# Last expert turn of each pass: weight loads unrolled and partly split in halves, PE waits per half, and an earlier scatter

A Trainium2 kernel in raw Bass, reviewed for correctness before it was run.

## The reference

~~~python
import math
import jax
import jax.numpy as jnp
from jax import lax
import numpy as np
D_MODEL = 1024
BATCH = 1
SEQ = 256
DEPTH = 1
HEAD_DIM = 64
DIFF_WIDTH = D_MODEL // 2
DIFF_V_DIM = 2 * HEAD_DIM
N_DIFF_HEADS = DIFF_WIDTH // DIFF_V_DIM
MOBA_WIDTH = D_MODEL - DIFF_WIDTH
N_MOBA_HEADS = MOBA_WIDTH // HEAD_DIM
MIX_WIDTH = DIFF_WIDTH + MOBA_WIDTH
DQ_COLS = N_DIFF_HEADS * 2 * HEAD_DIM
DK_COLS = N_DIFF_HEADS * 2 * HEAD_DIM
DV_COLS = N_DIFF_HEADS * DIFF_V_DIM
MQ_COLS = N_MOBA_HEADS * HEAD_DIM
MK_COLS = N_MOBA_HEADS * HEAD_DIM
MV_COLS = N_MOBA_HEADS * HEAD_DIM
IN_WIDTH = DQ_COLS + DK_COLS + DV_COLS + MQ_COLS + MK_COLS + MV_COLS
Q_BLOCK = 128
MOBA_Q_BLOCK = 64
MOBA_BLOCK = 256
MOBA_TOPK = 3
N_BUCKETS = 32
MAX_DISTANCE = 128
N_BIAS_HEADS = N_DIFF_HEADS + N_MOBA_HEADS
N_GROUPS = 4
EXPERTS_PER_GROUP = 8
N_EXPERTS = N_GROUPS * EXPERTS_PER_GROUP
EXPERT_TOPK = 2
EXPERT_FF = D_MODEL // 2
EPS = 1e-6
NEG = -1e30
kernel_name = "hymba_diff_moba_hmoe_block"
def rmsnorm(x, gain):
    xf = x.astype(jnp.float32)
    y = xf * lax.rsqrt(jnp.mean(xf * xf, axis=-1, keepdims=True) + EPS)
    return (y * gain.astype(jnp.float32)).astype(x.dtype)
def rel_bucket(dist):
    n = jnp.maximum(dist, 0)
    max_exact = N_BUCKETS // 2
    nf = jnp.maximum(n, 1).astype(jnp.float32)
    large = max_exact + (jnp.log(nf / max_exact) / math.log(MAX_DISTANCE / max_exact)
                         * (N_BUCKETS - max_exact)).astype(jnp.int32)
    large = jnp.minimum(large, N_BUCKETS - 1)
    return jnp.where(n < max_exact, n, large)
def diff_attention(q, k, v, lam, bias_table):
    b, h, _, s, dh = q.shape
    nqb = s // Q_BLOCK
    qb = q.reshape(b, h, 2, nqb, Q_BLOCK, dh).transpose(3, 0, 1, 2, 4, 5)
    k_pos = jnp.arange(s)
    scale = dh ** -0.5
    def block(args):
        qi, i = args
        q_pos = i * Q_BLOCK + jnp.arange(Q_BLOCK)
        dist = q_pos[:, None] - k_pos[None, :]
        bias = jnp.moveaxis(bias_table[rel_bucket(dist)], -1, 0).astype(jnp.float32)
        sc = jnp.einsum('bhmqd,bhmkd->bhmqk', qi, k).astype(jnp.float32) * scale
        sc = sc + bias[None, :, None]
        sc = jnp.where(dist >= 0, sc, NEG)
        p = jax.nn.softmax(sc, axis=-1)
        a = p[:, :, 0] - lam * p[:, :, 1]
        return jnp.einsum('bhqk,bhkd->bhqd', a.astype(v.dtype), v)
    out = lax.map(block, (qb, jnp.arange(nqb)))
    return out.transpose(1, 2, 0, 3, 4).reshape(b, h, s, v.shape[-1])
def moba_attention(q, k, v, bias_table):
    b, h, s, dh = q.shape
    nkb = -(-s // MOBA_BLOCK)
    s_pad = nkb * MOBA_BLOCK
    pad = ((0, 0), (0, 0), (0, s_pad - s), (0, 0))
    k_p = jnp.pad(k, pad)
    v_p = jnp.pad(v, pad)
    kb = k_p.reshape(b, h, nkb, MOBA_BLOCK, dh)
    vb = v_p.reshape(b, h, nkb, MOBA_BLOCK, dh)
    k_mean = jnp.mean(kb.astype(jnp.float32), axis=3)
    topk = min(MOBA_TOPK, nkb)
    nqb = s // MOBA_Q_BLOCK
    qb = q.reshape(b, h, nqb, MOBA_Q_BLOCK, dh).transpose(2, 0, 1, 3, 4)
    blk_pos = jnp.arange(MOBA_BLOCK)
    tab_t = bias_table.T.astype(jnp.float32)
    h_idx = jnp.arange(h)[None, :, None, None, None]
    scale = dh ** -0.5
    gather = jax.vmap(jax.vmap(lambda blocks, idx: blocks[idx]))
    def block(args):
        qi, i = args
        q_pos = i * MOBA_Q_BLOCK + jnp.arange(MOBA_Q_BLOCK)
        own = (i * MOBA_Q_BLOCK) // MOBA_BLOCK
        g = jnp.einsum('bhqd,bhnd->bhqn', qi.astype(jnp.float32), k_mean)
        g = jnp.where(jnp.arange(nkb) < own, g, -jnp.inf)
        _, sel = lax.top_k(g, topk)
        valid = sel < own
        ks = gather(kb, sel)
        vs = gather(vb, sel)
        kpos_sel = sel[..., None] * MOBA_BLOCK + blk_pos
        dist_sel = q_pos[None, None, :, None, None] - kpos_sel
        s_sel = jnp.einsum('bhqd,bhqjkd->bhqjk', qi, ks).astype(jnp.float32) * scale
        s_sel = s_sel + tab_t[h_idx, rel_bucket(dist_sel)]
        s_sel = jnp.where(valid[..., None], s_sel, NEG)
        k_own = lax.dynamic_slice_in_dim(k_p, own * MOBA_BLOCK, MOBA_BLOCK, axis=2)
        v_own = lax.dynamic_slice_in_dim(v_p, own * MOBA_BLOCK, MOBA_BLOCK, axis=2)
        dist_own = q_pos[:, None] - (own * MOBA_BLOCK + blk_pos)[None, :]
        bias_own = jnp.moveaxis(bias_table[rel_bucket(dist_own)], -1, 0).astype(jnp.float32)
        s_own = jnp.einsum('bhqd,bhkd->bhqk', qi, k_own).astype(jnp.float32) * scale
        s_own = jnp.where(dist_own >= 0, s_own + bias_own[None], NEG)
        n_sel = topk * MOBA_BLOCK
        sc = jnp.concatenate([s_sel.reshape(b, h, MOBA_Q_BLOCK, n_sel), s_own], axis=-1)
        p = jax.nn.softmax(sc, axis=-1).astype(v.dtype)
        p_sel = p[..., :n_sel].reshape(b, h, MOBA_Q_BLOCK, topk, MOBA_BLOCK)
        p_own = p[..., n_sel:]
        return (jnp.einsum('bhqjk,bhqjkd->bhqd', p_sel, vs)
                + jnp.einsum('bhqk,bhkd->bhqd', p_own, v_own))
    out = lax.map(block, (qb, jnp.arange(nqb)))
    return out.transpose(1, 2, 0, 3, 4).reshape(b, h, s, dh)
def token_mixer(h, w_in, lq1, lk1, lq2, lk2, head_gain, w_out, rel_bias, lambda_init):
    b, s, _ = h.shape
    proj = h @ w_in
    splits = np.cumsum([DQ_COLS, DK_COLS, DV_COLS, MQ_COLS, MK_COLS]).tolist()
    dq, dk, dv, mq, mk, mv = jnp.split(proj, splits, axis=-1)
    dq = dq.reshape(b, s, N_DIFF_HEADS, 2, HEAD_DIM).transpose(0, 2, 3, 1, 4)
    dk = dk.reshape(b, s, N_DIFF_HEADS, 2, HEAD_DIM).transpose(0, 2, 3, 1, 4)
    dv = dv.reshape(b, s, N_DIFF_HEADS, DIFF_V_DIM).transpose(0, 2, 1, 3)
    mq = mq.reshape(b, s, N_MOBA_HEADS, HEAD_DIM).transpose(0, 2, 1, 3)
    mk = mk.reshape(b, s, N_MOBA_HEADS, HEAD_DIM).transpose(0, 2, 1, 3)
    mv = mv.reshape(b, s, N_MOBA_HEADS, HEAD_DIM).transpose(0, 2, 1, 3)
    lam = (jnp.exp(jnp.sum(lq1.astype(jnp.float32) * lk1.astype(jnp.float32)))
           - jnp.exp(jnp.sum(lq2.astype(jnp.float32) * lk2.astype(jnp.float32)))
           + lambda_init)
    y_diff = diff_attention(dq, dk, dv, lam, rel_bias[:, :N_DIFF_HEADS])
    y_diff = rmsnorm(y_diff, head_gain) * (1.0 - lambda_init)
    y_moba = moba_attention(mq, mk, mv, rel_bias[:, N_DIFF_HEADS:])
    y = jnp.concatenate([y_diff.transpose(0, 2, 1, 3).reshape(b, s, DIFF_WIDTH),
                         y_moba.transpose(0, 2, 1, 3).reshape(b, s, MOBA_WIDTH)], axis=-1)
    return y @ w_out
def hier_moe(h, w_group, b_group, w_expert, b_expert, w_gate, w_up, w_down):
    n = h.shape[0]
    rows = jnp.arange(n)
    gl = (h @ w_group + b_group).astype(jnp.float32)
    gp = jax.nn.softmax(gl, axis=-1)
    g_idx = jnp.argmax(gl, axis=-1)
    g_w = gp[rows, g_idx]
    el = (h @ w_expert + b_expert).astype(jnp.float32).reshape(n, N_GROUPS, EXPERTS_PER_GROUP)
    ep = jax.nn.softmax(el[rows, g_idx], axis=-1)
    tv, ti = lax.top_k(ep, EXPERT_TOPK)
    tv = tv / jnp.sum(tv, axis=-1, keepdims=True)
    wts = g_w[:, None] * tv
    e_idx = g_idx[:, None] * EXPERTS_PER_GROUP + ti
    gates = jnp.sum(jax.nn.one_hot(e_idx, N_EXPERTS, dtype=jnp.float32) * wts[..., None], axis=1)
    gates = gates.astype(h.dtype)
    def expert(acc, prm):
        wg, wu, wd, gt = prm
        hid = jax.nn.silu(h @ wg) * (h @ wu)
        return acc + gt[:, None] * (hid @ wd), None
    out, _ = lax.scan(expert, jnp.zeros_like(h), (w_gate, w_up, w_down, gates.T))
    return out
def setup_inputs(seed: int = 0) -> dict:
    key = jax.random.key(seed)
    ks = jax.random.split(key, 24)
    f32 = jnp.float32
    nrm = lambda k, shape, s: jax.random.normal(k, shape, f32) * s
    gain = lambda k, shape: 1.0 + 0.05 * jax.random.normal(k, shape, f32)
    d = D_MODEL
    return {
        "x": nrm(ks[0], (BATCH, SEQ, d), 1.0),
        "c": nrm(ks[1], (BATCH, d), 1.0),
        "w_ada": nrm(ks[2], (DEPTH, d, 6 * d), 0.5 * d ** -0.5),
        "b_ada": nrm(ks[3], (DEPTH, 6 * d), 0.01),
        "pre_mix_gain": gain(ks[4], (DEPTH, d)),
        "post_mix_gain": gain(ks[5], (DEPTH, d)),
        "pre_ffn_gain": gain(ks[6], (DEPTH, d)),
        "post_ffn_gain": gain(ks[7], (DEPTH, d)),
        "w_in": nrm(ks[8], (DEPTH, d, IN_WIDTH), d ** -0.5),
        "lambda_q1": nrm(ks[9], (DEPTH, HEAD_DIM), 0.1),
        "lambda_k1": nrm(ks[10], (DEPTH, HEAD_DIM), 0.1),
        "lambda_q2": nrm(ks[11], (DEPTH, HEAD_DIM), 0.1),
        "lambda_k2": nrm(ks[12], (DEPTH, HEAD_DIM), 0.1),
        "diff_head_gain": gain(ks[13], (DEPTH, DIFF_V_DIM)),
        "w_out": nrm(ks[14], (DEPTH, MIX_WIDTH, d), MIX_WIDTH ** -0.5),
        "rel_bias": nrm(ks[15], (N_BUCKETS, N_BIAS_HEADS), 0.5),
        "w_group": nrm(ks[16], (DEPTH, d, N_GROUPS), d ** -0.5),
        "b_group": nrm(ks[17], (DEPTH, N_GROUPS), 0.01),
        "w_expert": nrm(ks[18], (DEPTH, d, N_EXPERTS), d ** -0.5),
        "b_expert": nrm(ks[19], (DEPTH, N_EXPERTS), 0.01),
        "w_gate": nrm(ks[20], (DEPTH, N_EXPERTS, d, EXPERT_FF), d ** -0.5),
        "w_up": nrm(ks[21], (DEPTH, N_EXPERTS, d, EXPERT_FF), d ** -0.5),
        "w_down": nrm(ks[22], (DEPTH, N_EXPERTS, EXPERT_FF, d), EXPERT_FF ** -0.5),
    }
def reference(x, c, w_ada, b_ada, pre_mix_gain, post_mix_gain, pre_ffn_gain, post_ffn_gain,
              w_in, lambda_q1, lambda_k1, lambda_q2, lambda_k2, diff_head_gain, w_out,
              rel_bias, w_group, b_group, w_expert, b_expert, w_gate, w_up, w_down):
    b, s, d = x.shape
    for l in range(DEPTH):
        lambda_init = 0.8 - 0.6 * math.exp(-0.3 * l)
        mod = jax.nn.silu(c) @ w_ada[l] + b_ada[l]
        sh1, sc1, g1, sh2, sc2, g2 = jnp.split(mod, 6, axis=-1)
        h = rmsnorm(x, pre_mix_gain[l]) * (1.0 + sc1[:, None]) + sh1[:, None]
        y = token_mixer(h, w_in[l], lambda_q1[l], lambda_k1[l], lambda_q2[l], lambda_k2[l],
                        diff_head_gain[l], w_out[l], rel_bias, lambda_init)
        x = x + g1[:, None] * rmsnorm(y, post_mix_gain[l])
        h = rmsnorm(x, pre_ffn_gain[l]) * (1.0 + sc2[:, None]) + sh2[:, None]
        y = hier_moe(h.reshape(b * s, d), w_group[l], b_group[l], w_expert[l], b_expert[l],
                     w_gate[l], w_up[l], w_down[l]).reshape(b, s, d)
        x = x + g2[:, None] * rmsnorm(y, post_ffn_gain[l])
    return x
_drawn_inputs = setup_inputs
def setup_inputs(seed=0):
    import zlib
    import numpy as np
    out = dict(_drawn_inputs(seed))
    spreads = {}
    factors = {'post_ffn_gain': 4.15,
     'lambda_q1': 8.0,
     'lambda_k1': 2.767,
     'b_group': 3.262,
     'b_expert': 2.959}
    for name, (base, spread) in spreads.items():
        noise = np.random.default_rng([zlib.crc32(name.encode()), seed]).standard_normal(out[name].shape)
        drawn = base * np.exp(spread * noise) if base else spread * noise
        out[name] = jnp.asarray(drawn.astype(out[name].dtype))
    for name, factor in factors.items():
        out[name] = (out[name] * factor).astype(out[name].dtype)
    return out
~~~

## The kernel before

This version passed the check below.

Parts that the change does not touch are left out, as marked.

~~~python
import math
from contextlib import ExitStack
import concourse.bass as bass
from concourse import mybir
P = 128
SEQ, D = 256, 1024
TT = SEQ // P
DC = D // P
HEAD = 64
N_DIFF, N_MOBA = 4, 8
N_BIAS = N_DIFF + N_MOBA
PAIRS = N_DIFF + N_MOBA // 2
N_BUCKETS, MAX_DISTANCE = 32, 128
N_GROUPS, PER_GROUP = 4, 8
N_EXPERTS = N_GROUPS * PER_GROUP
FF = D // 2
FC = FF // P
EPS, NEG = 1e-6, -1e30
LAMBDA_INIT = 0.8 - 0.6 * math.exp(-0.3 * 0)
UW = 2048
RING = 12
AHEAD = 2
IN_FLIGHT = 3
HALF = 512
UPE = 6
UPT = 2 * UPE
SLOTS = 64
PASSES = SEQ // SLOTS
TURNS = N_EXPERTS // 2
LAST_TWO = TURNS // 2 - 1
ONEHOTS = 2 * TT + 1
SPARES = (8, 9, 10, 11)
def prologue_units():
    halves = [[("first", part, 2 * half + j) for part in (1, 0) for j in range(2)]
              + [("win", b, half) for b in range(2)] for half in range(2)]
    units = halves[0] + halves[1]
    ada2 = [("ada", a, k) for a in (1, 2) for k in range(DC)]
    between = (3, 2, 3, 8)
    for b in range(2, 6):
        units += [("win", b, 0), ("win", b, 1)]
        units += ada2[:between[b - 2]]
        ada2 = ada2[between[b - 2]:]
    return units + [("wout", u, 0) for u in (2, 3, 0, 1)]
UNITS = prologue_units()
BASE = len(UNITS)
UNIT_AT = {u: n for n, u in enumerate(UNITS)}
ADA_ORDER = [u for u in UNITS if u[0] == "ada"]
def slot_of(n):
    return n % RING
def uses_of(n):
    return n // RING + 1
def buckets():
# ... lines 53 to 59 left out
    for d in range(SEQ):
        if out and out[-1][2] == bucket(d):
            out[-1][1] = d
        else:
            out.append([d, d, bucket(d)])
    return out
def build(nc, x, c, w_ada, b_ada, pre_mix_gain, post_mix_gain, pre_ffn_gain, post_ffn_gain, w_in,
# ... lines 67 to 69 left out
    ALU, ACT, AX = mybir.AluOpType, mybir.ActivationFunctionType, mybir.AxisListType
    ctx = ExitStack()
    with ctx:
        def sb(name, shape, dt=f32, at=ctx):
            return at.enter_context(nc.sbuf_tensor(name, shape, dt))
        def sem(name):
            return ctx.enter_context(nc.semaphore(name))
        W = [sb(f"W{slot}", [P, UW]) for slot in range(RING)]
        X = sb("X", [P, TT, D])
# ... lines 79 to 83 left out
        slot_no = sb("slot_no", [P, 2 * TT * SLOTS])
        num32 = sb("num32", [P, TT, N_EXPERTS])
        gcols = sb("gcols", [P, DC])
        scol = sb("scol", [P, DC])
# ... lines 88 to 91 left out
        hgain = sb("hgain", [P, 1])
        wr = sb("wr", [P, DC, N_GROUPS + N_EXPERTS])
        brow = sb("brow", [1, N_GROUPS + N_EXPERTS])
        LE = N_EXPERTS + 1
        PG = sb("PG", [P, LE, 4, TT])
        posm = PG[:, :, 0, :].rearrange("p e t -> p t e")
        def gates(part):
            return PG[:, 0:N_EXPERTS, 1 + part, :].rearrange("p e t -> p t e")
        cur = sb("cur", [P, 2, 2, TT])
        cur16 = sb("cur16", [P, 2, 2, 3, TT], bf16)
        gate16 = sb("gate16", [P, TT, N_EXPERTS], bf16)
        maxcnt = sb("maxcnt", [1, 1], i32)
        rt = sb("rt", [P, 10, TT, N_EXPERTS])
        logits = sb("logits", [P, TT, N_GROUPS + N_EXPERTS])
        before16 = sb("before16", [P, P], bf16)
        ones16 = sb("ones16", [P, P], bf16)
        m16 = sb("m16", [P, TT, N_EXPERTS], bf16)
        early = ExitStack()
        toe = sb("toe", [P, N_BIAS, SEQ], at=early)
        S = sb("S", [P, 2, 2, 3 * P], at=early)
        PT = sb("PT", [P, 2, 3 * P], at=early)
# ... lines 113 to 118 left out
        MOD = sb("MOD", [P, 6 * D], at=early)
# ... lines 120 to 125 left out
        V = [sb(f"V{n}", [P, UW]) for n in range(len(SPARES))]
        H3 = sb("H3", [P, 3, TT, D], bf16)
        GU = sb("GU", [P, 2 * FF])
        XT = sb("XT", [P, DC, 2 * SLOTS])
        SG = sb("SG", [P, FC, 2 * SLOTS])
        HT = sb("HT", [P, FC, 2 * SLOTS])
        YH = sb("YH", [P, D], f32r)
        YL = sb("YL", [P, D], f32r)
        OH = sb("OH", [P, 2, TT, 2 * SLOTS], bf16)
        ST = sb("ST", [P, 2, SEQ], f32r)
        gcol = sb("gcol", [P, 2])
        junk = W[0][:, 0:D]
        PS = ctx.enter_context(nc.psum_tensor("PS", [P, 8, 512], f32))
        OUT = PS[:, 0:4, :].rearrange("p (t n) f -> p t (n f)", t=TT)
        ACC = PS[:, 4:8, :].rearrange("p (t n) f -> p t (n f)", t=TT)
        line_dram = nc.dram_tensor("line_dram", [N_BIAS, 3 * P], f32).ap()
        unit_in = [sem(f"unit_in{s}") for s in range(RING)]
        spare_in = {u: sem(f"spare_in{u}") for u in SPARES}
        ada_used, first_used, win_used = sem("ada_used"), sem("first_used"), sem("win_used")
        first_in = {n: sem(f"first_in{n}") for n, unit in enumerate(UNITS) if unit[0] == "first"}
        bank_zero = sem("bank_zero")
        c_mm, gain_mm, gcol_ready, scale_mm, scale_ready, shift_mm, shift_ready, hT_act, hT_dve = (
# ... lines 148 to 151 left out
            sem(n) for n in ("c_in", "ada_b_in", "ada_b_rest", "pre_gain_in", "gain_in", "tab_in", "lam_in"))
        router_in, hgain_in, line_out, toe_in = (sem(n) for n in ("router_in", "hgain_in", "line_out", "toe_in"))
        mod_zero, rest_zero, consts, table_set, pool_step = (sem(n) for n in ("mod_zero", "rest_zero", "consts", "table_set", "pool_step"))
        c_silu, mod_mm, mod_row = (sem(n) for n in ("c_silu", "mod_mm", "mod_row"))
        stat_sq, stat_std, stat_inv = sem("stat_sq"), sem("stat_std"), sem("stat_inv")
        h_ready, hT_mm, hT_ready = sem("h_ready"), sem("hT_mm"), sem("hT_ready")
        proj_ready, lam_sum, lam_exp, lam_ready = (sem(n) for n in ("proj_ready", "lam_sum", "lam_exp", "lam_ready"))
        score_mm, score_read, negmax, exp_ready, prob_ready = (sem(n) for n in ("score_mm", "score_read", "negmax", "exp_ready", "prob_ready"))
        pt_mm, pt_ready, pv_mm, y_ready = (sem(n) for n in ("pt_mm", "pt_ready", "pv_mm", "y_ready"))
        sq_mm, rms_ready, inv_rms, diag_ready, rms_mm, ydiff_ready = (
            sem(n) for n in ("sq_mm", "rms_ready", "inv_rms", "diag_ready", "rms_mm", "ydiff_ready"))
        out_mm, x2_ready, logit_mm, dve_step = (sem(n) for n in ("out_mm", "x2_ready", "logit_mm", "dve_step"))
        group_sub, group_exp, pair_sub, pair_exp = (sem(n) for n in ("group_sub", "group_exp", "pair_sub", "pair_exp"))
        gate_turned = sem("gate_turned")
        out_half, y_sq, y_sum, h_half = sem("out_half"), sem("y_sq"), sem("y_sum"), sem("h_half")
        first_onehot, gates_ready, pg_filled = (sem(n) for n in ("first_onehot", "gates_ready", "pg_filled"))
        routed, pos_mm, placed = (sem(n) for n in ("routed", "pos_mm", "placed"))
        unit_used = [sem("even_used"), sem("odd_used")]
        onehot_ready, prep_mm, gather_mm, scatT_ready, xt_act, xt_dve = (
            sem(n) for n in ("onehot_ready", "prep_mm", "gather_mm", "scatT_ready", "xt_act", "xt_dve"))
        gu_read, gt_mm, silu_ready, hid_ready = (sem(n) for n in ("gu_read", "gt_mm", "silu_ready", "hid_ready"))
        zero_ready, part_ready, rest_ready, h3_ready = (
            sem(n) for n in ("zero_ready", "part_ready", "rest_ready", "h3_ready"))
        yh_ready, yl_ready, scat_mm = sem("yh_ready"), sem("yl_ready"), sem("scat_mm")
        gu_half, yh_half, yl_half = sem("gu_half"), sem("yh_half"), sem("yl_half")
        down_half = [sem("even_down_half"), sem("odd_down_half")]
        cur_ready, pass_shift, final_row, stored = sem("cur_ready"), sem("pass_shift"), sem("final_row"), sem("stored")
        final_scaled = sem("final_scaled")
        gained, warm = sem("gained"), sem("warm")
        block = ctx.enter_context(nc.Block())
        def projection_bank(b, half):
            return 4 + half if b == 1 else half
        def value_bank(g):
            return 6 + g % 2 if g < N_DIFF else 6
        def output_chunk(g):
            return g if g < N_DIFF else 4 + g
        ON_TENSOR = (2, 3, 6, 7)
        FIRST_DONE = {(1, 0): 2, (1, 1): 4, (0, 0): 8, (0, 1): 13, (1, 2): 17, (1, 3): 21, (0, 2): 25, (0, 3): 30}
        def by_twos(eng, two):
            two(0)
            with eng.Fori(1, LAST_TWO) as i:
                two(i)
            two(LAST_TWO)
        def spread_columns(v):
            return v.rearrange("p e (t o) -> p t e o", o=1).to_broadcast([P, TT, 2, SLOTS])
        def most_tokens(eng):
            eng.wait_ge(placed, 1)
            return eng.value_load(maxcnt[0:1, 0:1], min_val=0, max_val=SEQ)
        def more_passes(eng, most, one_pass, p=1):
            with eng.If(most > SLOTS * p):
                one_pass(p)
                if p + 1 < PASSES:
                    more_passes(eng, most, one_pass, p + 1)
        def all_passes(eng, one_pass):
            one_pass(0)
            more_passes(eng, most_tokens(eng), one_pass)
        def turns_before(i, odd, p):
            return i * 2 + (odd + TURNS * p)
        def units_before(i, odd, p, u):
            return i * (2 * UPE) + (UPE * odd + u + TURNS * UPE * p)
        def turn_in_pass(i, odd):
            return odd if isinstance(i, int) and i == 0 else 2
        def is_last(i, odd):
            return isinstance(i, int) and i == LAST_TWO and odd == 1
        def unit_of(u, which):
            return 2 * u + which
        def is_spare(i, odd, v, p):
            return p == 0 and isinstance(i, int) and i == 0 and odd == 0 and v in SPARES
        def unit_at(i, odd, v, p):
            return V[SPARES.index(v)] if is_spare(i, odd, v, p) else W[slot_of(BASE + v)]
        def unit_arrived(eng, i, odd, v, p):
            if is_spare(i, odd, v, p):
                eng.wait_ge(spare_in[v], 16)
                return
            fills = uses_of(BASE + v) + odd + TURNS * p - (v in SPARES)
            eng.wait_ge(unit_in[slot_of(BASE + v)], i * 32 + 16 * fills)
        def both_used(eng, units):
            eng.wait_ge(unit_used[0], units)
            eng.wait_ge(unit_used[1], units)
        def unit_source(e, u):
            if u < 4:
                w = (w_gate, w_up)[u // 2]
                v = w.rearrange("l e (h p k) f -> h (l e) p (k f)", p=P, h=2)[u % 2]
            else:
                v = w_down.rearrange("l e (h p k) f -> h (l e) p (k f)", p=P, h=2)[u - 4]
            return v[bass.ds(e, 1)].rearrange("a p f -> (a p) f")
        @block.sync
        def _(sp):
            def load(n, source):
                k = source.shape[1]
                sp.dma_start(W[slot_of(n)][:].rearrange("p (k f) -> p k f", k=k), source).then_inc(unit_in[slot_of(n)], 16)
            def wait_reader(n):
                kind, a, b = UNITS[n]
                if kind == "first":
                    sp.wait_ge(first_used, FIRST_DONE[a, b])
                    if a == 1:
                        sp.wait_ge(scale_mm, b // 2 + 1)
                elif kind == "ada":
                    sp.wait_ge(ada_used, ADA_ORDER.index(UNITS[n]) + 1)
                elif kind == "win":
                    sp.wait_ge(win_used, 2 * (a + 1))
                else:
                    sp.wait_ge(out_mm, TT)
            for n, (kind, a, b) in enumerate(UNITS):
                if n >= RING:
                    wait_reader(n - RING)
                    sp.wait_ge(unit_in[slot_of(n - IN_FLIGHT)], 16 * uses_of(n - IN_FLIGHT))
                elif n >= AHEAD:
                    sp.wait_ge(unit_in[n - AHEAD], 16)
                if kind == "first":
                    at = a * D + b // 2 * HALF
                    rows = w_ada[0].rearrange("(k p) n -> p k n", p=P)[:, 4 * (b % 2):4 * (b % 2) + 4, at:at + HALF]
                    for pair, landed in ((0, first_in[n]), (1, unit_in[n])):
                        sp.dma_start(W[n][:, 2 * pair * HALF:2 * (pair + 1) * HALF].rearrange("p (k f) -> p k f", k=2),
                                     rows[:, 2 * pair:2 * pair + 2, :]).then_inc(landed, 16)
                elif kind == "ada":
                    load(n, w_ada[0, b * P:(b + 1) * P, a * UW:(a + 1) * UW].rearrange("p (k f) -> p k f", k=1))
                elif kind == "win":
                    load(n, w_in[0].rearrange("(h k p) n -> h p k n", h=2, p=P)[b][:, :, a * 512:(a + 1) * 512])
                else:
                    load(n, w_out[0].rearrange("(h k p) n -> h p k n", h=4, p=P)[a])
            def fetch(v, e, into, landed):
                sp.dma_start(into[:], unit_source(e, v // 2)).then_inc(landed, 16)
            def stream(p):
                first = TURNS * UPE * p
                for v in range(UPT):
                    if p == 0 and v in SPARES:
                        sp.wait_ge(pt_mm, PAIRS)
                        if v > SPARES[1]:
                            sp.wait_ge(pv_mm, PAIRS)
                            sp.wait_ge(gained, 2)
                        fetch(v, v % 2, V[SPARES.index(v)], spare_in[v])
                        continue
                    if p == 0:
                        wait_reader(BASE + v - RING)
                    else:
                        sp.wait_ge(unit_used[v % 2], first - UPE + v // 2 + 1)
                    fetch(v, v % 2, W[slot_of(BASE + v)], unit_in[slot_of(BASE + v)])
                if p == 0:
                    for v in SPARES:
                        wait_reader(BASE + v - RING)
                        fetch(v, 2 + v % 2, W[slot_of(BASE + v)], unit_in[slot_of(BASE + v)])
                    for v in range(UPT):
                        if v not in SPARES:
                            sp.wait_ge(unit_used[v % 2], v // 2 + 1)
                            fetch(v, 2 + v % 2, W[slot_of(BASE + v)], unit_in[slot_of(BASE + v)])
                with sp.Fori(2 if p == 0 else 1, TURNS) as i:
                    for v in range(UPT):
                        sp.wait_ge(unit_used[v % 2], i * UPE + (first + v // 2 + 1 - UPE))
                        fetch(v, i * 2 + v % 2, W[slot_of(BASE + v)], unit_in[slot_of(BASE + v)])
            stream(0)
            more_passes(sp, most_tokens(sp), stream)
            out_v = out[0].rearrange("(t p) d -> p t d", p=P)
            for part in range(2 * TT):
                t, cols = part // 2, slice(part % 2 * 512, part % 2 * 512 + 512)
                sp.wait_ge(final_row, part + 1)
                sp.dma_start(out_v[:, t, cols], Hn[:, t, cols]).then_inc(stored, 16)
            sp.wait_ge(stored, 16 * 2 * TT)
        @block.gpsimd
        def _(pool):
            def on_all(row, n):
                return bass.AP(row.tensor, row.offset, [[0, P], [1, n]])
            nc.gpsimd.memset(ones[:], 1.0).then_inc(pool_step, 1)
            nc.gpsimd.memset(epsb[:], EPS).then_inc(consts, 1)
            pool.wait_ge(pool_step, 1)
            nc.gpsimd.affine_select(out=ident[:], in_=ones[:], compare_op=ALU.is_equal, fill=0.0, base=0,
                                    pattern=[[-1, P]], channel_multiplier=1).then_inc(consts, 1)
            nc.gpsimd.affine_select(out=before, in_=ones[:], compare_op=ALU.is_gt, fill=0.0, base=0,
                                    pattern=[[1, P]], channel_multiplier=-1).then_inc(consts, 1)
            nc.gpsimd.iota(slot_no[:], pattern=[[0, 2 * TT], [1, SLOTS]], base=0, channel_multiplier=0,
                           allow_small_or_imprecise_dtypes=True).then_inc(consts, 1)
            nc.gpsimd.iota(num32[:], pattern=[[0, TT], [1, N_EXPERTS]], base=-64, channel_multiplier=0,
                           allow_small_or_imprecise_dtypes=True).then_inc(consts, 1)
            nc.gpsimd.memset(S[:, 0, 0, 0:2 * P], 0.0).then_inc(bank_zero, 1)
# ... lines 326 to 330 left out
            for lo, hi, b in spread:
                nc.gpsimd.tensor_scalar(line[:, P - 1 + lo:P + hi], ones[0:N_BIAS, 0:1].to_broadcast([N_BIAS, hi - lo + 1]),
                                        tabT[:, b:b + 1], None, ALU.mult).then_inc(table_set, 1)
            pool.wait_ge(table_set, len(spread))
            pool.dma_start(line_dram, line[:]).then_inc(line_out, 16)
            pool.wait_ge(line_out, 16)
            pool.wait_ge(unit_in[slot_of(UNIT_AT["win", 2, 1])], 16 * uses_of(UNIT_AT["win", 2, 1]))
            pool.dma_start(toe[:], bass.AP(line_dram.tensor, 0, [[1, P], [3 * P, N_BIAS], [1, SEQ]])).then_inc(toe_in, 16)
            pool.wait_ge(unit_in[slot_of(UNIT_AT["win", 5, 1])], 16 * uses_of(UNIT_AT["win", 5, 1]))
            with nc.allow_non_contiguous_dma(reason="router columns"):
                pool.dma_start(gain[:, 1, :], on_all(post_mix_gain, D)).then_inc(gain_in, 16)
                pool.dma_start(gain[:, 2, :], on_all(pre_ffn_gain, D)).then_inc(gain_in, 16)
# ... lines 343 to 368 left out
            def prepare(turn, buf, m, n):
                pool.wait_ge(cur_ready, m)
                if not isinstance(n, int) or n:
                    pool.wait_ge(onehot_ready, n * ONEHOTS)
                if not (isinstance(turn, int) and turn == TURNS - 1):
                    column(turn + 1, 1 - buf)
                for t in range(TT):
                    for which in (0, 1):
                        nc.gpsimd.tensor_scalar(OH[:, buf, t, which * SLOTS:(which + 1) * SLOTS], slot_no[:, 0:SLOTS],
                                                cur[:, buf, which, t:t + 1], None, ALU.is_equal).then_inc(onehot_ready, 1)
                nc.gpsimd.tensor_copy(cur16[:, buf, :, :, :], PG[:, bass.ds(turn * 2, 2), 1:4, :]).then_inc(onehot_ready, 1)
            def one_pass(p):
                at = TURNS * p
                if p == 0:
                    pool.wait_ge(placed, 1)
# ... lines 384 to 386 left out
                else:
                    pool.wait_ge(pass_shift, p)
                    pool.wait_ge(prep_mm, TURNS * p)
                    pool.wait_ge(cur_ready, at)
                    column(0, 0)
# ... lines 392 to 404 left out
        def _(act):
# ... lines 406 to 529 left out
            def half_square(n, source, half):
                cols = slice(half * FF, half * FF + FF)
                nc.scalar.activation(sq[:, cols], source[:, cols], ACT.Square, accum_out=st[:, 16 + n:17 + n]).then_inc(stat_sq if half else y_sq, 1)
            def half_root(n, count):
                act.wait_ge(y_sum, count)
# ... lines 535 to 564 left out
            def one_pass(p):
                if p:
                    act.wait_ge(scat_mm, TURNS * p)
                def output_high(buf, units):
                    both_used(act, units)
# ... lines 570 to 587 left out
                def silu(n):
                    act.wait_ge(gate_turned, n + 1)
                    nc.scalar.activation(SG[:].rearrange("p k s -> p (k s)"), PS[:, 0, :], ACT.Silu).then_inc(silu_ready, 1)
                def slots(n, buf, used, bank=0):
                    act.wait_ge(prep_mm, n + 1)
                    if used:
                        act.wait_ge(scat_mm, n - 1)
                    nc.scalar.copy(ST[:, buf, :], PS[:, bank, :].bitcast(bf16)[:, 0:SEQ]).then_inc(scatT_ready, 1)
                    for which in (0, 1):
                        rows = slice(which * SLOTS, (which + 1) * SLOTS)
                        nc.scalar.copy(gcol[rows, buf:buf + 1], PS[rows, bank, SEQ + which:SEQ + which + 1]).then_inc(scatT_ready, 1)
                def two(i):
                    for odd in (0, 1):
# ... lines 601 to 619 left out
                if p:
                    act.wait_ge(scat_mm, end)
            most = most_tokens(act)
            one_pass(0)
            more_passes(act, most, one_pass)
            act.wait_ge(scat_mm, TURNS)
            root_mean(6, ACC[:, 0, :], junk)
            act.wait_ge(final_scaled, 1)
            root_mean(7, ACC[:, 1, :], junk)
        @block.vector
        def _(dve):
# ... lines 631 to 635 left out
            def ada(n):
                _, a, k = ADA_ORDER[n]
                at = UNIT_AT[ADA_ORDER[n]]
                dve.wait_ge(unit_in[slot_of(at)], 16 * uses_of(at))
                if n:
                    dve.wait_ge(ada_used, n)
# ... lines 642 to 644 left out
            first_ops = [0]
            def first(part, k, half, begin=0, end=HALF):
                at = UNIT_AT["first", part, 2 * half + k // 4]
                dve.wait_ge((unit_in if k % 4 > 1 else first_in)[at], 16)
                if first_ops[0]:
                    dve.wait_ge(first_used, first_ops[0])
# ... lines 651 to 698 left out
            def scores(g):
# ... lines 700 to 703 left out
                for t, cols, j in ((0, slice(0, P), slice(P - 1, None, -1)), (1, slice(P, 3 * P), slice(2 * P - 1, None, -1))):
                    if g < N_DIFF:
                        bias = toe[:, g:g + 1, j].to_broadcast([P, 2, cols.stop - cols.start])
                    else:
                        h = N_DIFF + 2 * (g - N_DIFF)
                        bias = toe[:, h:h + 2, j]
                    nc.vector.tensor_tensor(S[:, g % 2, :, cols], PS[:, 2:4, cols], bias, ALU.add).then_inc(score_read, 1)
                for t, cols in ((0, slice(0, P)), (1, slice(P, 3 * P))):
                    dve.wait_ge(score_read, 2 * g + 1 + t)
# ... lines 713 to 805 left out
            R = [rt[:, k, :, :] for k in range(10)]
            L = logits[:]
            G, E = L[:, :, 0:N_GROUPS], L[:, :, N_GROUPS:]
# ... lines 809 to 842 left out
            nc.vector.tensor_tensor(OH[:, 0, :, :].rearrange("p t (e s) -> p t e s", e=2),
                                    slot_no[:].rearrange("p (t e s) -> p t e s", t=TT, e=2),
                                    spread_columns(PG[:, 0:2, 0, :]), ALU.is_equal).then_inc(first_onehot, 1)
            nc.vector.tensor_reduce(maxcnt[:], PS[0:1, 1, 64:64 + N_EXPERTS], AX.X, ALU.max).then_inc(placed, 1)
            def gate_parts():
                dve.wait_ge(group_exp, 1)
# ... lines 849 to 865 left out
            def one_pass(p):
                if p:
                    dve.wait_ge(scat_mm, TURNS * p)
                    dve.wait_ge(onehot_ready, ONEHOTS * TURNS * p)
                    nc.vector.tensor_scalar(PG[:, :, 0, :], PG[:, :, 0, :], -float(SLOTS), None, ALU.add).then_inc(pass_shift, 1)
                def output_low(buf, done):
# ... lines 872 to 908 left out
                if p:
                    dve.wait_ge(scat_mm, TURNS * (p + 1))
            most = most_tokens(dve)
            one_pass(0)
            more_passes(dve, most, one_pass)
            dve.wait_ge(scat_mm, TURNS)
            nc.vector.tensor_tensor(Hn[:, 1, :], ACC[:, 1, :], G2[:], ALU.mult).then_inc(final_scaled, 1)
            dve.wait_ge(stat_sq, 7)
# ... lines 917 to 926 left out
        def _(pe):
            def arrived(unit):
                at = UNIT_AT[unit]
                pe.wait_ge(unit_in[slot_of(at)], 16 * uses_of(at))
            pe.wait_ge(consts, 5)
            def sum_rows(parts, first_bank):
# ... lines 933 to 952 left out
            def scale_columns(half):
# ... lines 954 to 956 left out
                if half == 0:
                    pe.wait_ge(c_silu, 1)
                    for k in ON_TENSOR:
                        at = UNIT_AT["first", 1, k // 4]
                        pe.wait_ge(unit_in[at], 16)
                        for col in range(4):
                            nc.tensor.matmul(PS[:, 2, col:col + 1], W[at][:, k % 4 * HALF + col * P:k % 4 * HALF + (col + 1) * P], cS[:, k:k + 1],
# ... lines 964 to 1125 left out
            last.then_inc(sq_mm, 1)
            def project_out(t, rows, begin, end):
                for k in rows:
                    arrived(("wout", k // 2, 0))
# ... lines 1130 to 1194 left out
            E = N_EXPERTS
# ... lines 1196 to 1205 left out
            def one_pass(p):
                def gather(n, buf, turn):
                    if turn or p:
                        pe.wait_ge(onehot_ready, n * ONEHOTS + 2 * TT)
                    else:
                        pe.wait_ge(first_onehot, 1)
                    if turn == 1 and not p:
                        pe.wait_ge(scatT_ready, 3)
                    if turn == 2 or p:
                        pe.wait_ge(yl_ready, n - 1)
                    for k in range(DC):
                        first = k // 4 * FF + k % 4
                        for t in range(TT):
                            for part in range(3):
                                last = nc.tensor.matmul(PS[:, 2 + k // 4, k % 4 * P:(k % 4 + 1) * P], H3[:, part, t, first:first + FF - 3:4],
                                                        OH[:, buf, t, :], start=(t == 0 and part == 0),
                                                        stop=(t == TT - 1 and part == 2))
                        if k % 4 == 3:
                            last.then_inc(gather_mm, 1)
                def turn_over_half(up, done):
                    for k in range(FC):
                        first = up * FF + k // 2 * 2 * P + k % 2
                        last = nc.tensor.matmul(PS[:, up, k * P:(k + 1) * P], GU[:, first:first + 2 * P - 1:2], ident[:],
                                                start=True, stop=True)
                    last.then_inc(done, 1)
# ... lines 1231 to 1236 left out
                def prepare(n, buf, bank=0):
# ... lines 1238 to 1242 left out
                    for t in range(TT):
                        for part in range(3):
                            last = nc.tensor.matmul(PS[:, bank, SEQ:SEQ + 2], OH[:, buf, t, :], cur16[:, buf, :, part, t],
                                                    start=(t == 0 and part == 0), stop=(t == TT - 1 and part == 2))
                    last.then_inc(prep_mm, 1)
                def scatter(n, buf):
                    for y, ready in ((YH, yh_ready), (YL, yl_ready)):
                        pe.wait_ge(ready, n + 1)
                        for t in range(TT):
                            for half in range(2):
                                last = nc.tensor.matmul(PS[:, 4 + 2 * t + half, :], ST[:, buf, t * P:(t + 1) * P],
                                                        y[:, half * 512:half * 512 + 512],
                                                        start=False, stop=True, skip_group_check=True)
                    last.then_inc(scat_mm, 1)
                def halves_of(which):
                    return slice(which * SLOTS, (which + 1) * SLOTS)
                def gate_up(n, i, odd):
                    late = not (turn_in_pass(i, odd) or p)
                    pe.wait_ge(xt_act, n + 1)
                    if not late:
                        pe.wait_ge(scatT_ready, n * 3 + 3)
                    for u in range(4):
                        if u == 1:
                            pe.wait_ge(xt_dve, n + 1)
                        if u == 3:
                            transpose_gate(n)
                            if late:
                                prepare(n, odd, 3)
                        for which in (0, 1):
                            unit_arrived(pe, i, odd, unit_of(u, which), p)
                        for q in range(4):
                            k = 4 * (u % 2) + q
                            for which in (0, 1):
                                rows = halves_of(which)
                                last = nc.tensor.matmul(PS[rows, u // 2, :], XT[:, k, rows],
                                                        unit_at(i, odd, unit_of(u, which), p)[:, q * FF:(q + 1) * FF],
                                                        start=(k == 0), stop=(k == DC - 1))
                                if q == 3:
                                    last.then_inc(unit_used[which], 1)
                def down(n, i, odd):
                    pe.wait_ge(hid_ready, n + 1)
                    for u in (4, 5):
                        for which in (0, 1):
                            unit_arrived(pe, i, odd, unit_of(u, which), p)
                        for q in range(4):
                            k = 2 * (u - 4) + q // 2
                            for which in (0, 1):
                                rows = halves_of(which)
                                last = nc.tensor.matmul(PS[rows, 2 + q % 2, :], HT[:, k, rows],
                                                        unit_at(i, odd, unit_of(u, which), p)[:, q * FF:(q + 1) * FF],
                                                        start=(k == 0), stop=(k == FC - 1))
                                if q == 3:
                                    last.then_inc(unit_used[which], 1)
                def last_down(n):
                    pe.wait_ge(hid_ready, n + 1)
                    for u in (4, 5):
                        for which in (0, 1):
                            unit_arrived(pe, LAST_TWO, 1, unit_of(u, which), p)
                        for q in ((0, 1, 2, 3) if u == 4 else (0, 2, 1, 3)):
                            k = 2 * (u - 4) + q // 2
                            for which in (0, 1):
                                rows = halves_of(which)
                                last = nc.tensor.matmul(PS[rows, 2 + q % 2, :], HT[:, k, rows],
                                                        unit_at(LAST_TWO, 1, unit_of(u, which), p)[:, q * FF:(q + 1) * FF],
                                                        start=(k == 0), stop=(k == FC - 1))
                                if q == 3:
                                    last.then_inc(unit_used[which], 1)
                                elif u == 5 and q == 2:
                                    last.then_inc(down_half[which], 1)
                def last_scatter(n):
                    for half in range(2):
                        for y, ready, part in ((YH, yh_ready, yh_half), (YL, yl_ready, yl_half)):
                            if half == 0:
                                pe.wait_ge(part, p + 1)
                            else:
                                pe.wait_ge(ready, n + 1)
                            for t in range(TT):
# ... lines 1320 to 1323 left out
                def two(i):
                    for odd in (0, 1):
                        n = turns_before(i, odd, p)
                        turn = turn_in_pass(i, odd)
                        gather(n, odd, turn)
                        if turn:
                            transpose_up(n - 1)
                        if turn or p:
                            prepare(n, odd)
                        if turn == 2:
                            scatter(n - 2, odd)
                        if turn:
                            pe.wait_ge(xt_act, n + 1)
                            pe.wait_ge(xt_dve, n + 1)
                            if odd:
                                down(n - 1, i, 0)
                            else:
                                down(n - 1, i - 1, 1)
                        gate_up(n, i, odd)
                by_twos(pe, two)
                end = TURNS * (p + 1)
                transpose_up(end - 1)
                scatter(end - 2, 0)
                last_down(end - 1)
                last_scatter(end - 1)
            all_passes(pe, one_pass)
_INS = ["x", "c", "w_ada", "b_ada", "pre_mix_gain", "post_mix_gain", "pre_ffn_gain", "post_ffn_gain", "w_in",
        "lambda_q1", "lambda_k1", "lambda_q2", "lambda_k2", "diff_head_gain", "w_out", "rel_bias",
        "w_group", "b_group", "w_expert", "b_expert", "w_gate", "w_up", "w_down"]
_OUT = ((1, 256, 1024), "float32")
def kernel(**inputs):
    import numpy as _np
    import concourse.bacc as _bacc
    from concourse import mybir as _mybir
    from concourse.bass_utils import run_bass_kernel_spmd as _run
    nc = _bacc.Bacc("TRN2", target_bir_lowering=False, num_devices=1)
    arrays, args = {}, []
    for name in _INS:
        a = _np.ascontiguousarray(inputs[name])
        arrays[f"in_{name}_dram"] = a
        args.append(nc.dram_tensor(f"in_{name}_dram", a.shape, _mybir.dt.from_np(a.dtype), kind="ExternalInput").ap())
    args.append(nc.dram_tensor("out_0_dram", _OUT[0], _mybir.dt.from_np(_np.dtype(_OUT[1])), kind="ExternalOutput").ap())
# ... lines 1366 to 1369 left out
~~~

## The change

The end of a pass is bound by the arrival of the last expert pair's weights, so the final turn's loads leave the `Fori` and units 3 and 5 (second half of up, second half of down) are fetched as two 1024-column halves. The first half lands on a new semaphore pair `half_in` and the second on the slot's `unit_in`, so PE can start two of a unit's four column blocks before the rest has landed. The scatter of the turn before last moves into the final `gate_up`, where PE would otherwise wait for weights. This shortens the tail after the last byte arrives.

~~~diff
--- before.py
+++ after.py
@@ -28,8 +28,9 @@
 PASSES = SEQ // SLOTS
 TURNS = N_EXPERTS // 2
 LAST_TWO = TURNS // 2 - 1
 ONEHOTS = 2 * TT + 1
+HALVED = (3, 5)
 SPARES = (8, 9, 10, 11)
 def prologue_units():
     halves = [[("first", part, 2 * half + j) for part in (1, 0) for j in range(2)]
               + [("win", b, half) for b in range(2)] for half in range(2)]
@@ -166,8 +167,9 @@
         out_half, y_sq, y_sum, h_half = sem("out_half"), sem("y_sq"), sem("y_sum"), sem("h_half")
         first_onehot, gates_ready, pg_filled = (sem(n) for n in ("first_onehot", "gates_ready", "pg_filled"))
         routed, pos_mm, placed = (sem(n) for n in ("routed", "pos_mm", "placed"))
         unit_used = [sem("even_used"), sem("odd_used")]
+        half_in = [sem("even_half_in"), sem("odd_half_in")]
         onehot_ready, prep_mm, gather_mm, scatT_ready, xt_act, xt_dve = (
             sem(n) for n in ("onehot_ready", "prep_mm", "gather_mm", "scatT_ready", "xt_act", "xt_dve"))
         gu_read, gt_mm, silu_ready, hid_ready = (sem(n) for n in ("gu_read", "gt_mm", "silu_ready", "hid_ready"))
         zero_ready, part_ready, rest_ready, h3_ready = (
@@ -224,8 +226,14 @@
                 eng.wait_ge(spare_in[v], 16)
                 return
             fills = uses_of(BASE + v) + odd + TURNS * p - (v in SPARES)
             eng.wait_ge(unit_in[slot_of(BASE + v)], i * 32 + 16 * fills)
+        def halves_arrived(eng, u, q, p):
+            for which in (0, 1):
+                if q == 0 and u in HALVED:
+                    eng.wait_ge(half_in[which], 16 * (len(HALVED) * p + HALVED.index(u) + 1))
+                elif q == (2 if u in HALVED else 0):
+                    unit_arrived(eng, LAST_TWO, 1, unit_of(u, which), p)
         def both_used(eng, units):
             eng.wait_ge(unit_used[0], units)
             eng.wait_ge(unit_used[1], units)
         def unit_source(e, u):
@@ -294,12 +302,21 @@
                     for v in range(UPT):
                         if v not in SPARES:
                             sp.wait_ge(unit_used[v % 2], v // 2 + 1)
                             fetch(v, 2 + v % 2, W[slot_of(BASE + v)], unit_in[slot_of(BASE + v)])
-                with sp.Fori(2 if p == 0 else 1, TURNS) as i:
+                with sp.Fori(2 if p == 0 else 1, TURNS - 1) as i:
                     for v in range(UPT):
                         sp.wait_ge(unit_used[v % 2], i * UPE + (first + v // 2 + 1 - UPE))
                         fetch(v, i * 2 + v % 2, W[slot_of(BASE + v)], unit_in[slot_of(BASE + v)])
+                e, used = N_EXPERTS - 2, (TURNS - 1) * UPE + first
+                for u in range(UPE):
+                    halves = (slice(0, D), slice(D, 2 * D)) if u in HALVED else (slice(0, 2 * D),)
+                    for cols in halves:
+                        for which in (0, 1):
+                            sp.wait_ge(unit_used[which], used + u + 1 - UPE)
+                            slot = slot_of(BASE + unit_of(u, which))
+                            sp.dma_start(W[slot][:, cols], unit_source(e + which, u)[:, cols]).then_inc(
+                                unit_in[slot] if cols is halves[-1] else half_in[which], 16)
             stream(0)
             more_passes(sp, most_tokens(sp), stream)
             out_v = out[0].rearrange("(t p) d -> p t d", p=P)
             for part in range(2 * TT):
@@ -1263,15 +1280,20 @@
                         pe.wait_ge(scatT_ready, n * 3 + 3)
                     for u in range(4):
                         if u == 1:
                             pe.wait_ge(xt_dve, n + 1)
+                        if u == 2 and is_last(i, odd):
+                            scatter(n - 1, 1 - odd)
                         if u == 3:
                             transpose_gate(n)
                             if late:
                                 prepare(n, odd, 3)
-                        for which in (0, 1):
-                            unit_arrived(pe, i, odd, unit_of(u, which), p)
                         for q in range(4):
+                            if is_last(i, odd):
+                                halves_arrived(pe, u, q, p)
+                            elif q == 0:
+                                for which in (0, 1):
+                                    unit_arrived(pe, i, odd, unit_of(u, which), p)
                             k = 4 * (u % 2) + q
                             for which in (0, 1):
                                 rows = halves_of(which)
                                 last = nc.tensor.matmul(PS[rows, u // 2, :], XT[:, k, rows],
@@ -1295,11 +1317,10 @@
                                     last.then_inc(unit_used[which], 1)
                 def last_down(n):
                     pe.wait_ge(hid_ready, n + 1)
                     for u in (4, 5):
-                        for which in (0, 1):
-                            unit_arrived(pe, LAST_TWO, 1, unit_of(u, which), p)
-                        for q in ((0, 1, 2, 3) if u == 4 else (0, 2, 1, 3)):
+                        for q in range(4):
+                            halves_arrived(pe, u, q, p)
                             k = 2 * (u - 4) + q // 2
                             for which in (0, 1):
                                 rows = halves_of(which)
                                 last = nc.tensor.matmul(PS[rows, 2 + q % 2, :], HT[:, k, rows],
@@ -1342,9 +1363,8 @@
                         gate_up(n, i, odd)
                 by_twos(pe, two)
                 end = TURNS * (p + 1)
                 transpose_up(end - 1)
-                scatter(end - 2, 0)
                 last_down(end - 1)
                 last_scatter(end - 1)
             all_passes(pe, one_pass)
 _INS = ["x", "c", "w_ada", "b_ada", "pre_mix_gain", "post_mix_gain", "pre_ffn_gain", "post_ffn_gain", "w_in",
~~~

## The check

The check is the build for the chip, then a run in the instruction-level simulator with its race detector on. The run must end, and the outputs must be finite and agree with the reference within bounds. The ways it can end:

A. it passes
B. a data race: two accesses to the same memory (SBUF, PSUM or DRAM) that nothing orders, a PSUM bank conflict among them
C. a semaphore race: a wait that different increments can meet, or an increment or clear that is not ordered with a wait and can change what the wait sees
D. deadlock or hang: instructions wait on each other for ever, whether the build finds the cycle, the simulator stops, or the run times out
E. NaN or inf turns up in an output or on the way
F. wrong values: finite, but they differ from the reference by more than the check allows
G. a read of memory that was never written or still holds another tile's data, or an access out of bounds
H. the build refuses the kernel: no space, an operand or instruction that the hardware rules do not allow, or a check of the builder such as low-precision accumulation
I. the chip stops the program with an error

## The review, before the run

**Semaphore `half_in[which]` (highest risk).** Each pass increments it twice per parity: the first half of unit 3, then the first half of unit 5. PE waits for `16 * (len(HALVED) * p + HALVED.index(u) + 1)`, which is 16 for unit 3 and 32 for unit 5 in pass 0. The totals agree. The question is whether unit 5's DMA can be in flight while PE still waits for 16.

`unit_used` in pass 0, in PE order:
- `gate_up(14)` ends at 88.
- `down(14)` ends at 90.
- `gate_up(15)` ends at 94.
- `last_down(15)` ends at 96.

SP waits for `used + u + 1 - UPE` with `used` = 90. Unit 3 is issued at 88, unit 4 at 89 and unit 5 at 90. In `two(LAST_TWO)` with odd = 1, PE runs `down(n - 1, i, 0)` and only then `gate_up(n, i, odd)`. The value 90 is therefore reached before PE arrives at the unit 3 wait.

SP waits for no completion between the two first halves. Both DMAs of one parity can be outstanding on one semaphore while PE waits for 16 of a possible 32. Sharing the SP queue does not order their completions. The Trainium skill's "DMA: Bandwidth & Descriptors" says the up to 16 engines finish independently, and that two in-flight DMAs on one semaphore can satisfy the earlier wait too soon. Some engines' unit 5 increments can stand in for missing unit 3 increments, so the matmul could read columns not yet landed.

The older code avoids this: `first_in` has one semaphore per unit, `spare_in` one per spare, and `unit_in` one per slot. A slot is refilled only after the previous fill has been waited for and used. `half_in` separates even from odd, but not unit 3 from unit 5. This is the place that deserves the least trust.

**`unit_in` counts.** Only the last half increments the slot's semaphore (`cols is halves[-1]`), so each fill still adds 16. The formula in `unit_arrived` holds for the last turn. Safe.

**Loop bounds.** `Fori(…, TURNS - 1)` ends at turn 14 and the unrolled part does turn 15. Experts 30 and 31, slots and thresholds equal those of the old iteration i = 15. Later passes start at 1 and also match.

**Slices.** Units are [128, 2048]. Blocks q = 0, 1 lie in columns 0–1023 and q = 2, 3 in 1024–2047. `halves_arrived` waits at q = 0 and q = 2, or once at q = 0 for whole units. Safe.

**`last_down` order.** The order is now 0, 1, 2, 3 for unit 5. Bank 2 takes q = 0 and q = 2, so `down_half` at q == 2 still follows bank 2's final matmul (k = 3). Bank 3 ends at q = 3. Accumulation starts and stops are unchanged.

**Moved scatter.** `scatter(n - 1, 1 - odd)` is turn 14 with buffer 0, the same call as the removed `scatter(end - 2, 0)`. It writes banks 4–7 between the finished gate group in bank 0 and the start of the up group in bank 1. `scat_mm` keeps its count and order.

It waits for YH and YL of turn 14, which depend on `down(14)`, already issued. It would hang only if ACT or DVE put work needing turn 15's up, or `silu(15)`, before those outputs. Their turn bodies are partly left out. The steady-state order, with `down(n-1)` before `gate_up(n)`, makes that unlikely.

**Slot reuse.** Both halves wait until turn 14 has used the same unit, and `unit_used` rises only at q == 3, after both halves are read. Safe.

**Build and numerics.** Two more semaphores fit. Shapes are legal, and the math is the same apart from the order of independent matmuls.

Chances: A 20%, B 5%, C 66%, D 4%, E 1%, F 1%, G 1%, H 1%, I 1%.

Forecast: C.

## The result

The version failed with a semaphore race.

~~~text
SemaphoreRace: PE (I-4409) waits for semaphore $205 even_half_in >= 16, which can be met by SP (I-298) (incremented it to 16) and also by SP (I-310) (incremented it to 32): on hardware the wait may pass after either.
~~~

## The repair

A later version passed the same check. Against the failing version:

~~~diff
--- before.py
+++ after.py
@@ -162,19 +162,19 @@
         sq_mm, rms_ready, inv_rms, diag_ready, rms_mm, ydiff_ready = (
             sem(n) for n in ("sq_mm", "rms_ready", "inv_rms", "diag_ready", "rms_mm", "ydiff_ready"))
         out_mm, x2_ready, logit_mm, dve_step = (sem(n) for n in ("out_mm", "x2_ready", "logit_mm", "dve_step"))
         group_sub, group_exp, pair_sub, pair_exp = (sem(n) for n in ("group_sub", "group_exp", "pair_sub", "pair_exp"))
         gate_turned = sem("gate_turned")
         out_half, y_sq, y_sum, h_half = sem("out_half"), sem("y_sq"), sem("y_sum"), sem("h_half")
         first_onehot, gates_ready, pg_filled = (sem(n) for n in ("first_onehot", "gates_ready", "pg_filled"))
         routed, pos_mm, placed = (sem(n) for n in ("routed", "pos_mm", "placed"))
         unit_used = [sem("even_used"), sem("odd_used")]
-        half_in = [sem("even_half_in"), sem("odd_half_in")]
+        half_in = {u: [sem(f"even_half_in{u}"), sem(f"odd_half_in{u}")] for u in HALVED}
         onehot_ready, prep_mm, gather_mm, scatT_ready, xt_act, xt_dve = (
             sem(n) for n in ("onehot_ready", "prep_mm", "gather_mm", "scatT_ready", "xt_act", "xt_dve"))
         gu_read, gt_mm, silu_ready, hid_ready = (sem(n) for n in ("gu_read", "gt_mm", "silu_ready", "hid_ready"))
         zero_ready, part_ready, rest_ready, h3_ready = (
             sem(n) for n in ("zero_ready", "part_ready", "rest_ready", "h3_ready"))
         yh_ready, yl_ready, scat_mm = sem("yh_ready"), sem("yl_ready"), sem("scat_mm")
         gu_half, yh_half, yl_half = sem("gu_half"), sem("yh_half"), sem("yl_half")
         down_half = [sem("even_down_half"), sem("odd_down_half")]
         cur_ready, pass_shift, final_row, stored = sem("cur_ready"), sem("pass_shift"), sem("final_row"), sem("stored")
@@ -224,19 +224,19 @@
         def unit_arrived(eng, i, odd, v, p):
             if is_spare(i, odd, v, p):
                 eng.wait_ge(spare_in[v], 16)
                 return
             fills = uses_of(BASE + v) + odd + TURNS * p - (v in SPARES)
             eng.wait_ge(unit_in[slot_of(BASE + v)], i * 32 + 16 * fills)
         def halves_arrived(eng, u, q, p):
             for which in (0, 1):
                 if q == 0 and u in HALVED:
-                    eng.wait_ge(half_in[which], 16 * (len(HALVED) * p + HALVED.index(u) + 1))
+                    eng.wait_ge(half_in[u][which], 16 * (p + 1))
                 elif q == (2 if u in HALVED else 0):
                     unit_arrived(eng, LAST_TWO, 1, unit_of(u, which), p)
         def both_used(eng, units):
             eng.wait_ge(unit_used[0], units)
             eng.wait_ge(unit_used[1], units)
         def unit_source(e, u):
             if u < 4:
                 w = (w_gate, w_up)[u // 2]
                 v = w.rearrange("l e (h p k) f -> h (l e) p (k f)", p=P, h=2)[u % 2]
@@ -309,19 +309,19 @@
                         fetch(v, i * 2 + v % 2, W[slot_of(BASE + v)], unit_in[slot_of(BASE + v)])
                 e, used = N_EXPERTS - 2, (TURNS - 1) * UPE + first
                 for u in range(UPE):
                     halves = (slice(0, D), slice(D, 2 * D)) if u in HALVED else (slice(0, 2 * D),)
                     for cols in halves:
                         for which in (0, 1):
                             sp.wait_ge(unit_used[which], used + u + 1 - UPE)
                             slot = slot_of(BASE + unit_of(u, which))
                             sp.dma_start(W[slot][:, cols], unit_source(e + which, u)[:, cols]).then_inc(
-                                unit_in[slot] if cols is halves[-1] else half_in[which], 16)
+                                unit_in[slot] if cols is halves[-1] else half_in[u][which], 16)
             stream(0)
             more_passes(sp, most_tokens(sp), stream)
             out_v = out[0].rearrange("(t p) d -> p t d", p=P)
             for part in range(2 * TT):
                 t, cols = part // 2, slice(part % 2 * 512, part % 2 * 512 + 512)
                 sp.wait_ge(final_row, part + 1)
                 sp.dma_start(out_v[:, t, cols], Hn[:, t, cols]).then_inc(stored, 16)
             sp.wait_ge(stored, 16 * 2 * TT)
         @block.gpsimd
~~~

## Which parts matter

Each of these was run through the same check:

- only the part of the repair at lines 233 to 233 (from `eng.wait_ge(half_in[which], 16 * (len(HALVED) * p + HALVED.index(u) + `) of the failing version: was refused by the build ("IndexError: list index out of range /   line 196, in by_twos: two(LAST_TWO) /   line 1363, in two: gate_up(n, i, odd)")
- only the part of the repair at lines 318 to 318 (from `unit_in[slot] if cols is halves[-1] else half_in[which], 16)`) of the failing version: was refused by the build ("IndexError: list index out of range /   line 1386, in kernel: build(nc, *args) /   line 246, in build: @block.sync")
- the repair without its part at lines 171 to 171 (from `half_in = [sem("even_half_in"), sem("odd_half_in")]`) of the failing version: was refused by the build ("IndexError: list index out of range /   line 1386, in kernel: build(nc, *args) /   line 246, in build: @block.sync")

## Why

**Cause.** `half_in = [sem("even_half_in"), sem("odd_half_in")]` gives one semaphore per parity. In the unrolled last turn, two DMAs of the same parity increment it: the first half of unit 3 and the first half of unit 5. PE tells them apart only by value, with `16 * (len(HALVED) * p + HALVED.index(u) + 1)`. In pass 0 that is 16 for unit 3 and 32 for unit 5.

**Nothing keeps the second increment behind the first wait.** Before each DMA, SP waits only for `unit_used[which]` to reach `used + u + 1 - UPE`. In pass 0 `used` is (16 − 1) · 6 = 90, so unit 3 is released at 88 and unit 5 at 90.

On PE, `two(LAST_TWO)` with odd = 1 runs `down(n - 1, i, 0)` before `gate_up(n, i, odd)`. That `down` raises each parity from 88 to 90. SP may therefore issue unit 5's first half before PE reaches the unit 3 wait inside `gate_up`. SP does not wait for unit 3's half to land either. Both increments can be pending while PE waits for 16.

**The message.** It says `even_half_in >= 16` can be met by I-298, which brought it to 16, and by I-310, which brought it to 32. The values 16 and 32 are those of pass 0. From unit 3's even first half to unit 5's even first half there are six DMAs, each with one wait before it. If each takes one number, that is 12, which is 310 − 298. The odd semaphore has the same structure, although the message names only the even one. The wait for 32 is not ambiguous in pass 0, because it needs both increments in full.

**The repair.** `half_in` becomes a dictionary with a semaphore for each halved unit and parity. SP increments `half_in[u][which]` and PE waits for `16 * (p + 1)`. Each semaphore now gets one increment of 16 per pass.

The next pass's increment needs a `unit_used` value that PE reaches only after using the same unit in the pass before, and hence after the earlier wait. A partial count from another DMA can no longer fill the wait. This restores the missing order of data and does not merely quiet the check.

**Which parts.** The three edits are one change of data structure. The definition, the wait and the increment have to change together. Each partial version shown was refused with `IndexError: list index out of range`, because `half_in[u]` with u = 3 does not exist in a list of two. Those runs show that the edits depend on one another. They do not single out one edit as the cure.

The rest of the failing change stays in the version that passed: the shorter `Fori`, the halved loads, the earlier `scatter(n - 1, 1 - odd)` and the new `last_down` order. None of it causes a failure in this check once the semaphores are separate.

**Not settled.** No run shows whether another order would also have passed, such as making SP wait for unit 3's half to land before it issues unit 5's. The evidence does not show that the simulator ever read unlanded bytes. The message reports an ambiguous wait.

## On a chip

It can do harm: the Trainium skill's "DMA: Bandwidth & Descriptors" says the engines of a DMA finish independently, and reports stale reads on trn2 when two DMAs in flight shared a semaphore. Here PE could read part of unit 3's first half while the slot still holds the previous turn's weights, which would give finite wrong values. Unit 5's half is six DMAs behind unit 3's on the queue, so how often this would happen is not shown.

## The review in hindsight

The review forecast C and named the semaphore and the pair of DMAs that the tool reported. The deciding step was to set SP's release values, 88 for unit 3 and 90 for unit 5, against PE's order. It found that "The value 90 is therefore reached before PE arrives at the unit 3 wait."

It did not stop at "The totals agree". It went on to ask whether the second increment could be pending during the first wait. The comparison with `first_in` and `spare_in`, whose semaphores each serve one load, and with `unit_in`, where each refill is held back until the earlier fill has been waited for and used, also pointed at what the repair does.

The doubt it left open about the moved scatter hanging was closed by the repaired version, which keeps that scatter and passes.

## What to carry to other kernels

When several DMAs increment one semaphore and waits tell them apart by value, agreement of the totals is not enough. For each wait below the final total, check that no later increment can be issued before that wait has passed, or before its issuer has waited for the increments that the wait counts. Order on the issuing queue does not count: the Trainium skill's DMA page says to use one semaphore per in-flight slot. When a load is split into pieces, check that every new completion semaphore has only one piece in flight at a time, or that its wait needs the increments of all the pieces in flight in full.
